# A change to a kernel

A Trainium2 kernel in raw Bass. Each change is traced through the code before it is run; then its result is given, and at the end why.

## The inputs

From the reference program:

~~~python
D_MODEL = 1024
BATCH = 1
SEQ = 256
DEPTH = 1
HEAD_DIM = 128
DSA_HEADS = 4
MOBA_HEADS = 4
IDX_HEADS = 8
IDX_DIM = 64
DSA_TOPK_MAX = 256
MOBA_BLOCK = 256
MOBA_TOPK = 3
D_FF = -(-8 * D_MODEL // 768) * 256
ROPE_THETA = 10000.0
EPS = 1e-6
NEG = -1e30
DSA_Q_BLOCK = 128
MOBA_Q_BLOCK = 32
DSA_W = DSA_HEADS * HEAD_DIM
MOBA_W = MOBA_HEADS * HEAD_DIM
IN_SIZES = (DSA_W, DSA_W, DSA_W, IDX_HEADS * IDX_DIM, IDX_DIM, IDX_HEADS,
            MOBA_W, MOBA_W, MOBA_W, D_MODEL, D_MODEL)
IN_W = sum(IN_SIZES)
N_MOD = 6
DEPTH_2 = 2
N_A_LAYERS = DEPTH_2 // 2
N_B_LAYERS = DEPTH_2 - N_A_LAYERS
D_FF_2 = 2816
CONV_WIDTH = 3
N_HEADS = 16
HEAD_DIM_2 = D_MODEL // N_HEADS
N_KV_GROUPS = 4
HEADS_PER_GROUP = N_HEADS // N_KV_GROUPS
CMP_BLOCK = 32
CMP_STRIDE = 16
CMP_HIDDEN = 4 * HEAD_DIM_2
SEL_BLOCK = 64
N_SELECT = 16
WINDOW = 512
N_BRANCH = 3
N_KV_SLOTS = 6
QUERY_CHUNK = 32
FORCE_SCORE = 1e9
MASK_SCORE = -1e30
_drawn_inputs = setup_inputs
def setup_inputs(seed=0):
    out = dict(first_inputs(seed))
    for name, value in second_inputs(seed + 1).items():
        if name != "x":
            out[name + "_2"] = value
    return out
def setup_inputs(seed=0):
    import zlib
    import numpy as np
    out = dict(_drawn_inputs(seed))
    spreads = {}
    factors = {'g_mix_norm': 3.996,
     'g_ffn_norm': 2.802,
     'g_q_dsa': 8.0,
     'g_k_dsa': 8.0,
     'g_q_moba': 8.0,
     'g_k_moba': 8.0,
     'ffn_norm_2': 4.331,
     'kv_norm_2': 8.0,
     'cmp_pos_2': 3.219,
     'cmp_b1_2': 61.434,
     'k_norm_2': 8.0,
     'q_norm_2': 8.0}
    for name, (base, spread) in spreads.items():
        noise = np.random.default_rng([zlib.crc32(name.encode()), seed]).standard_normal(out[name].shape)
        drawn = base * np.exp(spread * noise) if base else spread * noise
        out[name] = __import__('jax').numpy.asarray(drawn.astype(out[name].dtype))
    for name, factor in factors.items():
        out[name] = (out[name] * factor).astype(out[name].dtype)
    return out
~~~

## The kernel

This version passes the check below. Parts that the changes do not touch are left out, as marked.

~~~python
from contextlib import ExitStack
import numpy as np
import concourse.bass as bass
from concourse import mybir
ALU = mybir.AluOpType
ACT = mybir.ActivationFunctionType
F32 = mybir.dt.float32
F32R = mybir.dt.float32r
BF16 = mybir.dt.bfloat16
AX = mybir.AxisListType
P = 128
T = 256
TT = T // P
D = 1024
KT = D // P
FF = 2816
GC = 256
NJ = FF // GC
UNIT = 2048
RING = 3
EARLY = 6
EARLY_MODS = (2, 0, 3)
SIDE_MODS = (4, 5, 6)
SIDE = 2
LATE_MODS = (9, 10, 11)
LATE_AT = 100
LATE_BUFFER = (0, 1, 0, 1, 2, 3)
FIRST_PAIR = (2, 1, 2, 1, 2)
HD = 128
NH = 4
IH, ID = 8, 64
TOPK = 64
NQ, DH, NG = 16, 64, 4
CB, CS = 32, 16
NC = (T - CB) // CS + 1
EPS = 1e-6
NEG = -1e30
TAKEN = -3e38
HI_SCALE = (IH ** -0.5) * (ID ** -0.5)
C_ID, C_SEL, C_COSH, C_SINH = 0, 128, 256, 512
C_COSI, C_SINI, C_MASK, C_CM, C_CV, C_END = 768, 896, 1024, 1280, 1312, 1344
# ... lines 42 to 61 left out
NSA_STEPS = [(g, qt) for g in range(NG) for qt in range(TT)]
def nsa_units(step):
    return [(br, kt) for br in range(2) for kt in range(NSA_STEPS[step][1] + 1)]
THIRD = {("bb", 1): -1, ("qg", 1): -2}
def pair_no(pi):
    return 2 if pi < 0 else pi % 2
def slot_step(c):
    return [step for step in range(len(NSA_STEPS)) for _ in nsa_units(step)][c]
def make_plan():
    plan, units = [], []
    def add(kind, **a):
        item = dict(a, kind=kind)
        plan.append(item)
        return item
    def lin(stage, chunk, parts, before_evac=()):
        for part in range(parts):
            add("lin", stage=stage, chunk=chunk, part=part, parts=parts, unit=len(units))
            units.append((stage, chunk, part))
        plan.extend(before_evac)
        add("evac", stage=stage, chunk=chunk)
    def tgroup(stage, n, **a):
        return [dict(a, kind="tp", stage=stage, g=g) for g in range(n)]
    def ffn(f, stage, norm, then=None):
        body = add("ffn", f=f, stage=stage, norm=norm, unit=len(units) - 2)
        for j in range(NJ + 1):
            if 0 < j < NJ:
                units.extend([(stage, j, 0), (stage, j, 1)])
            if j > 0:
                units.append((stage + "_d", j - 1, 0))
        for q in range(4):
            if q == 3 and then:
                plan.extend(tgroup("norm", 2, norm=then))
            add("dn", of=body, q=q)
    def norm_rest(n):
        plan.extend(tgroup("norm", 4, norm=n)[2:])
        add("square")
    def begin_glu(stage, norm, pair=0, inside=None, frees=None):
        u = len(units)
        units.extend([(stage, 0, 0), (stage, 0, 1)])
        add("gu", unit=u, sub=0, pair=pair, frees=frees)
        norm_rest(norm) if inside is None else plan.extend(inside)
        add("gu", unit=u, sub=1, pair=pair)
    def lin_out(stage, then, inside=()):
        part(stage, 0, 0, 2, inside=inside)
        part(stage, 0, 1, 2)
        plan.extend(evac(stage, 0))
        add("lin", stage=stage, chunk=1, part=0, parts=2, unit=len(units))
        units.append((stage, 1, 0))
        by_token_tile(stage, 1, 1, 2, between=tgroup("norm", 2, norm=then))
    def nsa_attention():
        pairs = 2 * len(NSA_STEPS)
        def pair(i):
            a = [dict(kind="nexp", pair=i)] if i >= 0 else []
            a += [dict(kind="nscale", pair=i - 1)] if i >= 1 else []
            return a + [dict(kind=kind, pair=i + 1) for kind in ("nq", "nmax") if i + 1 < pairs]
        def pn(step):
            unit = sum(len(nsa_units(i)) for i in range(step))
            return [dict(kind="tp", stage="pn", g=0, c=unit + n_, step=step, br=br, kt=kt, last=(br, kt) == nsa_units(step)[-1])
                    for n_, (br, kt) in enumerate(nsa_units(step))]
        def one(kind, **a):
            return [dict(a, kind=kind)]
        def pc(tt):
            return one("tp", stage="pc", g=0, c=tt, tt=tt)
        part("gn", 0, 0, 1, [evac("gn"), tgroup("qn", 2, c=0), one("then split", unit=len(units) - 1), one("tp", stage="gnt", g=0)])
        part("qg", 1, 0, 2, inside=[one("nsa", c=0) + pair(-1), pair(0)])
        part("qg", 1, 1, 2, [pn(0), evac("qg", 1)], [pair(1), pair(2)], held=True)
        plan.extend(pair(3) + tgroup("qn", 2, c=1) + one("qss"))
        plan.extend(pair(4) + one("csq") + pn(1))
        plan.extend(pair(5) + one("nsa", c=1) + one("cs", tt=0))
        plan.extend(pair(6) + one("cse", tt=0) + one("cs2", tt=0) + one("cs", tt=1) + hold(5, 5) + pn(2))
        plan.extend(pair(7) + pc(0) + one("cse", tt=1) + one("cs2", tt=1) + one("nv", step=0))
        plan.extend(pair(8) + hold(4, 5) + pc(1) + one("nv", step=1) + one("nout", step=0) + pn(3))
        plan.extend(pair(9) + one("nv", step=2) + one("nout", step=1))
        plan.extend(pair(10) + one("nv", step=3) + pn(4) + one("nout", step=2))
        plan.extend(pair(11) + one("nout", step=3) + one("nv", step=4))
        plan.extend(pair(12) + pn(5) + one("nout", step=4))
        plan.extend(pair(13) + one("nv", step=5))
        plan.extend(pair(14) + pn(6) + one("nout", step=5))
        part("wo", 0, 0, 2, [pair(15), one("nv", step=6)], held=True)
        early = one("then split", unit=len(units) + 2 - RING)
        part("wo", 1, 0, 2, inside=[one("nscale", pair=15) + one("nout", step=6) + early, pn(7)], held=True)
        plan.extend(one("nv", step=7) + one("nout", step=7))
        add("then split", unit=len(units) + 2 - RING)
        part("wo", 0, 1, 2, [evac("wo", 0)])
        by_token_tile("wo", 1, 1, 2, between=tgroup("norm", 2, norm=8))
    def norm(n, plain):
        if plain:
            plan.extend(tgroup("norm", 4, norm=n))
            add("square")
        else:
            add("square")
            add("scale_x", norm=n)
            plan.extend(tgroup("normf", 4, norm=n))
    def attention(items):
        steps = []
        for i in range(len(items) + 2):
            s = []
            if i < len(items):
                s += [dict(items[i], kind="qk"), dict(items[i], kind="sm")]
            if 1 <= i <= len(items):
                s.append(dict(items[i - 1], kind="tp", stage="p", g=0))
            if i >= 2:
                s.append(dict(items[i - 2], kind="pv"))
            steps.append(s)
        return steps
    def by_token_tile(stage, chunk, number, parts, between=(), behind=(), last=False):
        u = len(units)
        units.append((stage, chunk, number))
        for tt in range(TT):
            add("lin", stage=stage, chunk=chunk, part=number, parts=parts, unit=u, sub=tt, subs=TT, by_tt=True)
            add("evac", stage=stage, chunk=chunk, tt=tt)
            if tt == 0:
                plan.extend(between)
        plan.extend(behind)
        if not last:
            add("then split", unit=u)
    def part(stage, chunk, number, parts, after=(), inside=(), held=False, pieces=False):
        subs = len(inside) if inside else 1
        for q in range(subs):
            add("lin", stage=stage, chunk=chunk, part=number, parts=parts, unit=len(units), sub=q, subs=subs)
            if inside:
                plan.extend(inside[q])
            if pieces:
                add("then piece", unit=len(units) - 1, q=q)
        units.append((stage, chunk, number))
        for a in after:
            plan.extend(a)
        if not held:
            add("then split", unit=len(units) - 1)
    def kvt(c, n):
        return [dict(kind="tp", stage="kvt", g=g, c=c) for g in range(n)]
    def evac(stage, chunk=0):
        return [dict(kind="evac", stage=stage, chunk=chunk)]
    def hold(times, at):
        return [dict(kind="hold", times=times, at=at)]
    def mod(m, half):
        return [dict(kind="mod", m=m, half=half)]
    def mod_load(m):
        return mod(m, 0) + mod(m, 1)
    def mod_row(m, half):
        return [dict(kind="tp", stage="mrow", g=m, c=half)]
    def mod_rows(m):
        return mod_row(m, 0) + mod_row(m, 1)
    def mod_row2(m):
        return [dict(kind="tp", stage="mrow2", g=m)]
    def mod_sum(m):
        return [dict(kind="tp", stage="mod", g=m)]
    def topk(tt, piece):
        return [dict(kind="topk", tt=tt, piece=piece)]
    def spread(steps, parts):
        n = 4 * parts
        quarters = [sum(steps[k * len(steps) // n:(k + 1) * len(steps) // n], []) for k in range(n)]
        return [quarters[4 * p_:4 * p_ + 4] for p_ in range(parts)]
# ... lines 215 to 221 left out
    plan.extend(mod_rows(2) + xt[:2] + mod_sum(2) + xt[2:] + mod_rows(0) + mod_sum(0) + mod_a[:1])
    add("then split", unit=-RING)
    plan.extend(xh[:2] + mod_load(3) + mod_load(1) + mod_rows(3))
    part("qi", 0, 0, 2, [mod_sum(1), [dict(kind="warm", times=10)], mod_a[1:], [dict(kind="then split", unit=1 - RING)], xh[2:]],
         [mod_sum(3) + mod_row(1, 0), mod_row(1, 1)])
    part("qi", 0, 1, 2, [evac("qi"), mod(4, 0)])
    part("ki", 0, 0, 1, [mod_row(4, 0), evac("ki"), mod(4, 1)])
    part("qb", 0, 0, 2, [mod_row(4, 1), [dict(kind="kir")], mod(5, 0)], [[dict(kind="tp", stage="kiu", g=0)], []])
    part("qb", 0, 1, 2, [mod_sum(4), tgroup("qi", 2), tgroup("ki", 1), mod_row(5, 0), evac("qb"), mod(5, 1)])
    part("kb", 0, 0, 2, [mod_row(5, 1), mod(6, 0)])
    part("kb", 0, 1, 2, [mod_sum(5), tgroup("qb", 2), mod_row(6, 0), evac("kb"), mod(6, 1)], [index[0], [], index[1], index[2]])
    rot = [[dict(kind="rot", tt=tt)] for tt in range(TT)] + [[dict(kind="rot scale")]]
    part("vb", 0, 0, 2, [mod_row(6, 1)], [[], index[3], index[4], index[5] + rot[0]])
    part("vb", 0, 1, 2, [mod_sum(6), evac("vb")], [rot[1], index[6], index[7], rot[2]])
    steps = attention([dict(b="moba", h=h, tt=tt) for h in range(NH) for tt in range(TT)])
    inside = spread(steps, 4)
    part("ga", 0, 0, 2, [topk(0, 0)], [tgroup("kb", 2) + inside[0][0]] + inside[0][1:])
    part("ga", 0, 1, 2, [evac("ga"), topk(0, 1)], inside[1])
    part("ga", 1, 0, 2, [topk(0, 2)], inside[2])
    part("ga", 1, 1, 2, [evac("ga", 1), topk(0, 3), mod(7, 0)], inside[3])
    part("qa", 0, 0, 2, [mod_row(7, 0), mod(7, 1), topk(1, 0)])
    part("qa", 0, 1, 2, [mod_row(7, 1), evac("qa"), mod(8, 0)])
    part("ka", 0, 0, 2, [mod_sum(7), mod_row(8, 0), mod(8, 1), topk(1, 1)])
    part("ka", 0, 1, 2, [tgroup("qa", 2), mod_row(8, 1), evac("ka")])
    part("va", 0, 0, 2, [mod_sum(8), topk(1, 2), topk(1, 3)])
    part("va", 0, 1, 2, [tgroup("ka", 2), evac("va")], held=True)
    steps = attention([dict(b="dsa", h=h, tt=tt) for h in range(NH) for tt in range(TT)])
    inside = spread(steps, 3)
    part("gb", 0, 0, 2, [], inside[0], held=True, pieces=True)
    part("gb", 0, 1, 2, [evac("gb")], inside[1], held=True, pieces=True)
    part("gb", 1, 0, 2, [tgroup("o", 4)[:2]], inside[2], pieces=True)
    part("gb", 1, 1, 2, [evac("gb", 1), tgroup("o", 4)[2:]])
    add("sigmoid")
    part("bb", 0, 0, 1, [mod_load(9)])
    part("ba", 0, 0, 1, [evac("bb", 0)])
    part("bb", 1, 0, 1, [mod_row2(9), evac("ba", 0), mod_sum(9), evac("bb", 1), tgroup("merged", 4)[:2]])
    add("mod_a", norm=1, half=0)
    by_token_tile("ba", 1, 0, 1, behind=mod_load(10))
    part("out1", 0, 0, 2, [mod_load(11)], [tgroup("merged", 4)[2:], []])
    part("out1", 0, 1, 2, [evac("out1", 0)])
    part("out1", 1, 0, 2)
    by_token_tile("out1", 1, 1, 2, last=True)
    add("square")
    add("scale_x", norm=1)
    plan.extend(mod_row2(10) + mod_row2(11) + mod_sum(10) + mod_sum(11))
    plan.extend(tgroup("normf", 4, norm=1)[:2] + hold(3, 4))
    begin_glu("f0", 1, FIRST_PAIR[0], tgroup("normf", 4, norm=1)[2:])
    add("then split", unit=len(units) - 3)
    ffn(0, "f0", 1, then=2)
    begin_glu("f1", 2, FIRST_PAIR[1], frees=3)
    ffn(1, "f1", 2, then=3)
    begin_glu("cv", 3)
    conv = [[dict(kind="conv", g=g)] for g in range(4)]
    glu_t = [dict(kind="gt", j=j) for j in range(4)]
    add("then split", unit=len(units) - 2)
    add("gp", j=0, half=1, unit=len(units) - 1)
    for j in range(1, 4):
# ... lines 279 to 286 left out
    part("cb", 1, 0, 2)
    plan.extend(tgroup("cb", 4)[:2])
    by_token_tile("cb", 1, 1, 2)
    lin_out("co", 4, [tgroup("cb", 4)[2:], []])
    begin_glu("f2", 4, FIRST_PAIR[2])
    ffn(2, "f2", 4, then=5)
    part("kv", 0, 0, 2, inside=[tgroup("norm", 4, norm=5)[2:] + [dict(kind="square")], []])
    part("kv", 0, 1, 2)
    plan.extend(evac("kv", 0))
    part("kv", 1, 0, 2)
    part("kv", 1, 1, 2, [kvt(0, 4), evac("kv", 1)])
    part("kv", 2, 0, 2)
    part("kv", 2, 1, 2, [evac("kv", 2)], [tgroup("norm", 4, norm=6)[:2], []])
    begin_glu("f3", 6, FIRST_PAIR[3], tgroup("norm", 4, norm=6)[2:] + [dict(kind="square")])
    ffn(3, "f3", 6, then=7)
    add("xp", unit=len(units) - 1)
    part("cm", 0, 0, 2, [tgroup("norm", 4, norm=7)[2:]])
    part("cm", 0, 1, 2, [evac("cm", 0)])
    part("cm", 1, 0, 2)
    part("cm", 1, 1, 2, [evac("cm", 1)], [[dict(kind="tp", stage="hc", g=0, c=0)], []])
    part("qg", 0, 0, 2, [[dict(kind="square")]], [[dict(kind="cmp", s=0)], [dict(kind="tp", stage="hc", g=0, c=1)],
                                                  [dict(kind="tp", stage="kc", g=0)], [dict(kind="cmp", s=1)]])
    part("qg", 0, 1, 2, [evac("qg", 0)], held=True)
    nsa_attention()
    begin_glu("f4", 8, FIRST_PAIR[4])
    ffn(4, "f4", 8)
    full, s = [], 0
    def split(upto):
        nonlocal s
        while s <= upto and s < len(units):
            full.append(dict(kind="split", unit=s))
            s += 1
    for item in plan:
        if item["kind"] == "then split":
            split(item["unit"] + RING)
            continue
        if item["kind"] == "then piece":
            u = item["unit"] + RING
            if item["q"] == 0:
# ... lines 326 to 330 left out
        if item["kind"] == "lin" and "sub" not in item:
            split(item["unit"] + RING)
        if item["kind"] == "gp":
            split(item["unit"] + RING)
        if item["kind"] == "ffn":
            n = 3 * NJ
# ... lines 337 to 339 left out
    def number(key, n=1):
        count[key] = count.get(key, 0) + n
        return count[key] - n
    raw, issue = {}, []
    unit_raw, pair_after, pi_of = {}, {}, {}
    def transfer(*entry):
        if entry[0] == "mod" and entry[1] in LATE_MODS:
            r = -LATE_AT - number("late")
        elif entry[0] == "mod" and entry[1] in SIDE_MODS:
            r = -1 - number("side")
        else:
            r = number("early") if entry[0] == "mod" and entry[1] in EARLY_MODS else EARLY + number("ring")
        raw[r] = entry
        issue.append(r)
        return r
    last_p = None
    for item in full:
        k = item["kind"]
        item["n"] = number("kind " + k)
        if k == "split" or (k == "piece" and item["q"] == 0):
            unit_raw[item["unit"]] = transfer("unit", item["unit"])
        if k == "mod":
            item["raw"] = transfer("mod", item["m"], item["half"])
        if k == "lin" and item["part"] == 0 and item.get("sub", 0) == 0:
            if (item["stage"], item["chunk"]) in (("cm", 0), ("qg", 0), ("wo", 0)) and count["pi"] % 2:
                number("pi")
            if item["stage"] == "bb" and item["chunk"]:
# ... lines 367 to 374 left out
        if k == "evac":
# ... lines 376 to 380 left out
            if st in ("qi", "qb", "kb", "qa", "ka"):
                item["rope"] = number("rope")
            if st in ("qb", "kb", "qa", "ka", "qg") or (st == "kv" and item["chunk"]):
                item["nq"] = number("nq")
        if k == "cmp" and item["s"] == 0:
            item["nq"] = number("nq")
        if k == "tp":
            item["tg"] = number("tg")
            if item["stage"] == "mrow":
# ... lines 390 to 396 left out
            if item["stage"] == "p":
                last_p = item["tg"], count.get("it tp", 0)
        if k == "ffn":
            item["tg"], item["hl"], item["gi"] = number("tg", NJ), number("hl", NJ), number("gi", NJ)
# ... lines 401 to 408 left out
        if k == "gt":
            item["tg"], item["gi"] = number("tg"), count["gi"] - 1
        if k in ("gu", "ffn", "nsa"):
            item["pairs_before"] = [count.get(f"pair{q}", 0) for q in range(2)]
        if k in ("qk", "sm", "pv") or (k == "tp" and item["stage"] == "p"):
            item["it"] = number("it " + k)
    find, made = {}, {}
    for item in full:
        k, st = item["kind"], item.get("stage")
        if k == "tp" and st in ("mrow", "mrow2"):
            find["of", item["g"]] = item["of"]
        if k == "tp" and st == "mod":
            find["sum of", find["of", item["g"]]] = item["tg"]
        if k == "tp":
            key = item["it"] if st == "p" else (item["c"], item["g"]) if "c" in item else item["g"]
            find["tg", st, key] = item["tg"]
            if st == "pn" and item["last"]:
                find["tg", "step", item["step"]] = item["tg"]
            if st in ("norm", "normf", "o", "merged", "cb"):
                made = dict(made, **{str(2 * item["g"] + q): ("tp", item["tg"]) for q in range(2)})
        if k == "xh":
            made = dict(made, **{str(2 * item["g"] + q): ("xh", item["g"]) for q in range(2)})
        if k == "evac" and (st == "qg" or (st == "kv" and item["chunk"])):
            find["nq", st, item["chunk"]] = item["nq"]
        if k == "lin":
# ... lines 434 to 447 left out
def turn(r):
    return (r - EARLY) // RING + 1
PAIRED = ("norm", "normf", "o", "merged")
def two_block_program(nc, A, out):
    plan, units, raws, issue, unit_raw, find, pair_after, freed = make_plan()
    def rows(w):
        return w.rearrange("(k p) n -> p k n", p=P)
# ... lines 455 to 460 left out
    def unit_source(u):
        stage, c, part = units[u]
        ks = slice(4 * part, 4 * part + 4)
        if stage in in_at:
# ... lines 465 to 468 left out
        if stage in plain:
# ... lines 470 to 472 left out
        if stage == "cv":
            v = rows(A["conv_w_in_2"][0])[:, ks, D:3 * D].rearrange("p k (s n) -> p k s n", s=2)
            return v[:, :, :, GC * c:GC * c + GC], UNIT
        if stage == "qg":
            return rows(A["nsa_w_qg_2"][0])[:, ks, 512 * c:512 * c + 512], UNIT
        if stage == "gn":
            return rows(A["nsa_w_qg_2"][0])[:, :, D:D + 48], KT * 48
        if stage == "cm":
# ... lines 481 to 485 left out
    with ExitStack() as ctx:
        def sb(name, shape, dt=F32):
            return ctx.enter_context(nc.sbuf_tensor(name, [P, *shape], dt))
        sems = {}
        def sem(name):
            if name not in sems:
                sems[name] = ctx.enter_context(nc.semaphore(name))
            return sems[name]
# ... lines 494 to 530 left out
        def carve(*shape):
            n = int(np.prod(shape))
            v = arena[:, used[0]:used[0] + n]
            used[0] += n
            assert used[0] <= arena_size, (used[0], arena_size)
            if len(shape) == 1:
                return v
            names = "abcd"[:len(shape)]
            return v.rearrange(f"p ({' '.join(names)}) -> p {' '.join(names)}",
                               **{k: s for k, s in zip(names[1:], shape[1:])})
# ... lines 541 to 603 left out
        v_bd = carve(NG, 256)
        gn = carve(TT, 48)
        q_n = carve(8, T)
        pqn = kv_d_flat[:, 0:1024].rearrange("p (t n) -> p t n", t=TT)
        pc_s = carve(16, 16)
        pc = carve(NQ, 32)
        pc_t = arena[:, 0:TT * 512].rearrange("p (t g q) -> p t g q", t=TT, g=NG)
        small = carve(64)
# ... lines 612 to 616 left out
        bank = [ctx.enter_context(nc.psum_tensor(f"bank{b}", [P, 512], F32)) for b in range(8)]
        def mask_of(item):
            if item["b"] == "dsa":
                return mask_d[:, item["tt"], 0:P * (item["tt"] + 1)]
            return const[:, C_MASK + P * (1 - item["tt"]):C_MASK + 2 * P]
        def wait_group(eng, tg):
            eng.wait_ge(sem(f"t_free{tg % 2}"), tg // 2 + 1)
        def wait_operand(eng, made):
            if made[0] == "xh":
                eng.wait_ge(sem("xh_done"), made[1] + 1)
            else:
                wait_group(eng, made[1])
        def wait_bank(eng, tg):
            if tg >= 2:
                eng.wait_ge(sem(f"t_free{tg % 2}"), tg // 2)
        def wait_pair(eng, pi):
            eng.wait_ge(sem(f"pair_free{pair_no(pi)}"), pair_after[pi])
        def wait_product(eng, stage, chunk):
            eng.wait_ge(sem("unit_used"), find["unit", stage, chunk] + 1)
        def act_group(item, jb):
            return item["tg"] + jb + (len(item["keys"]) if jb >= 2 else 0)
        def glu_bank(f, jb, tt):
            return bank[tt if jb else 2 * FIRST_PAIR[f] + tt]
# ... lines 640 to 642 left out
        def unit_view(ring, u, shape):
            v = ring[:, u % RING, 0:int(np.prod(shape))]
            names = "abc"[:len(shape)]
            return v.rearrange(f"p ({' '.join(names)}) -> p {' '.join(names)}",
                               **{k: s for k, s in zip(names[1:], shape[1:])})
        def unit_size(u):
            return unit_source(u)[1]
        class Tick:
            def __init__(self, eng, name):
                self.eng, self.sem, self.count = eng, sem(name), 0
            def __call__(self, ins):
                ins.then_inc(self.sem, 1)
                self.count += 1
                return self.count
            def wait(self, n=None):
                self.eng.wait_ge(self.sem, self.count if n is None else n)
            def step(self, ins):
                self(ins)
                self.wait()
        def ffn_loop():
            return 3, 3
# ... lines 664 to 666 left out
            def fill(slot, words, src):
                v, full = raw[:, slot, 0:words], sem(f"raw_full{slot}")
                if len(src.shape) == 3:
                    sp.dma_start(v.rearrange("p (k n) -> p k n", k=src.shape[1]), src).then_inc(full, 32)
                    return
                v = v.rearrange("p (k s n) -> p k s n", k=src.shape[1], s=2)
                for half_ in range(2):
                    sp.dma_start(v[:, :, half_, :], src[:, :, half_, :]).then_inc(full, 16)
# ... lines 675 to 742 left out
        def _(pool):
            tick = Tick(pool, "pool_tick")
            def inverse_root(dst, src, width, scale, done):
                tick.step(pool.tensor_scalar(src, src, 1.0 / width, EPS, ALU.mult, ALU.add))
                n = dst.free_size() if callable(dst.free_size) else dst.free_size
                hv = half[0:dst.shape[0], 0:n]
                if len(dst.shape) == 3:
                    hv = hv.rearrange("p (a b) -> p a b", a=dst.shape[1])
                ins = pool.tensor_tensor(dst, src, hv, ALU.pow)
                if scale != 1.0:
                    tick.step(ins)
                    ins = pool.tensor_scalar(dst, dst, scale, None, ALU.mult)
                ins.then_inc(sem(done), 1)
            tick.step(pool.memset(half[:, :], -0.5))
            for item in plan:
# ... lines 758 to 768 left out
                if k == "evac" and item["stage"] == "kv" and item["chunk"]:
                    pool.wait_ge(sem("qss_ready"), item["nq"] + 1)
                    at = slice(NG * (item["chunk"] - 1), NG * item["chunk"])
                    inverse_root(qr[:, :, at], qss[:, :, at], DH, 1.0, "qr_ready")
                if k == "evac" and item["stage"] == "qg":
                    pool.wait_ge(sem("qss_ready"), item["nq"] + 1)
                    c = item["chunk"]
# ... lines 776 to 779 left out
                if k == "lin" and item["stage"] == "kv" and item["chunk"] == 0 and item["part"] == 0 and item["sub"] == 0:
# ... lines 781 to 785 left out
                    pool.memset(v_bd, 0.0)
                    pool.memset(pc, 0.0)
                    pool.memset(kc_bd, 0.0)
                    pool.memset(hc_p, 0.0).then_inc(sem("zeros_ready"), 1)
        @block.scalar
        def _(act):
# ... lines 792 to 801 left out
            assert at == P
            def split(u, r, gate):
                act.wait_ge(sem(f"raw_full{r % RING}"), 32 * turn(r))
                if gate is not None:
                    act.wait_ge(sem("unit_used"), gate)
                words = unit_size(u)
                act.activation(w_hi[:, u % RING, 0:words], raw[:, r % RING, 0:words], ACT.Copy)\
                   .then_inc(sem("hi_ready"), 1)
            for item in plan:
                k = item["kind"]
                if k == "init":
                    act.wait_ge(sem("c_t_done"), 1)
                    act.activation(c_act[:, :, :], bank[5][:, 0:KT].unsqueeze(2).to_broadcast([P, KT, 32]), ACT.Silu)\
                       .then_inc(sem("c_ready"), 1)
                if k == "split":
                    u = item["unit"]
                    split(u, unit_raw[u], u - RING + 1 if u >= RING else None)
                if k == "piece":
                    u, q = item["unit"], item["q"]
# ... lines 821 to 839 left out
                if k == "square" and after_norm:
                    u = after_norm.pop()
                    split(u, unit_raw[u], u - RING + 1)
                if k == "xh":
                    g = item["g"]
# ... lines 845 to 853 left out
                if k == "xh" and g == 1:
                    for i, g in enumerate(("g_q_dsa", "g_k_dsa", "g_q_moba", "g_k_moba")):
                        act.dma_start(gains[:, i, :], A[g].to_broadcast([P, HD])).then_inc(sem("gains_full"), 16)
                    act.dma_start(const[:, C_COSH:], A["const"][:, C_COSH:]).then_inc(sem("tables_full"), 16)
                if k == "tp":
                    st, tg, g = item["stage"], item["tg"], item["g"]
                    b = bank[6 + tg % 2]
                    if st in PAIRED or st in ("qi", "qb", "kb", "qa", "ka", "ki", "kiu", "gnt", "kvt", "qn", "hc", "kc", "pc") or \
                            (st == "mrow" and item["c"] == 0) or st == "mrow2" or \
                            (st == "p" and item["it"] % 2 == 0) or (st == "pn" and item["c"] % 2 == 0):
                        act.wait_ge(sem("t_done"), tg + 1)
                    free = sem(f"t_free{tg % 2}")
# ... lines 866 to 891 left out
                    elif st == "kiu":
                        act.activation(kiw[:, :, :], b[:, 0:2 * P].rearrange("p (t n) -> p t n", t=TT)[:, :, 0:72], ACT.Copy)\
                           .then_inc(free, 1)
                    elif st == "gnt":
                        act.wait_ge(sem("rstd_ready"), 8)
                        for tt in range(TT):
                            ins = act.activation(gn[:, tt, :], b[:, P * tt:P * tt + 48], ACT.Sigmoid, scale=rstd[:, tt:tt + 1])
                        ins.then_inc(free, 1)
                    elif st == "qi":
# ... lines 901 to 904 left out
                    elif st == "kvt":
# ... lines 906 to 908 left out
                        act.activation(x2[64:128, s_, g0:g0 + 2, 0:T - 1], bv[64:128, :, 1:T], ACT.Copy)\
                           .then_inc(free, 1)
                    elif st == "qn":
                        m = 4 * item["c"] + 2 * g
                        act.activation(q_n[:, m:m + 2, :].rearrange("p a b -> p (a b)"), b[:, :], ACT.Copy)\
# ... lines 914 to 925 left out
                    elif st == "kc":
# ... lines 927 to 930 left out
                        ins.then_inc(free, 1)
                    elif st == "pc":
                        act.activation(pc_t[:, item["tt"]].rearrange("p a b -> p (a b)"), b[:, :], ACT.Copy).then_inc(free, 1)
                    elif st == "pn" and item["c"] % 2 == 0:
                        if item["c"] >= 8:
                            act.wait_ge(sem("nv_done"), slot_step(item["c"] - 8) + 1)
# ... lines 937 to 940 left out
                if k == "evac":
# ... lines 942 to 991 left out
                    elif st == "cm":
                        act.activation(hc[0:60], b[0][0:60, 0:256], ACT.Gelu_apprx_tanh).then_inc(free, 1)
                    elif st == "gn":
                        act.activation(gn_t[0:48, :], b[0][0:48, 0:T], ACT.Copy).then_inc(free, 1)
                    elif st == "qg":
                        act.wait_ge(sem("rstd_ready"), 8)
                        if c:
                            act.wait_ge(sem("qss_ready"), item["nq"])
                            act.wait_ge(sem("t_done"), find["tg", "qn", (0, 1)] + 1)
                        for tt in range(TT):
                            ins = act.activation(pqn[:, tt, :], b[tt][:, :], ACT.Copy, scale=rstd[:, tt:tt + 1])
# ... lines 1003 to 1005 left out
                if k == "qss":
                    wait_pair(act, find["pi", "qg", 1])
                    for tt in range(TT):
                        act.activation(junk[:, tt * 512:(tt + 1) * 512], pqn[:, tt, :], ACT.Square).then_inc(sem("qsq_done"), 1)
# ... lines 1010 to 1036 left out
                if k == "nexp":
# ... lines 1038 to 1049 left out
                    ins.then_inc(sem("nexp_done"), 1)
                if k == "nout":
                    step = item["step"]
                    g, qt = NSA_STEPS[step]
# ... lines 1054 to 1056 left out
                if k == "xp":
# ... lines 1058 to 1060 left out
                    u = after_norm.pop()
                    split(u, unit_raw[u], u - RING + 1)
                if k == "gp" and item["half"]:
                    j = item["j"]
# ... lines 1065 to 1081 left out
                        def next_split(q):
                            u = item["unit"] + (2 + 3 * (jb - 1) if jb else 0) + q + RING
                            if u >= len(units) or u < item["have"]:
                                return
                            split_at(u)
                        def split_at(u):
                            act.wait_ge(sem(f"raw_full{unit_raw[u] % RING}"), 32 * turn(unit_raw[u]) + two(32))
                            act.wait_ge(sem("unit_used"), u - RING + 1 + two(3))
                            act.activation(w_hi[:, u % RING, :], raw[:, unit_raw[u] % RING, :], ACT.Copy)\
                               .then_inc(sem("hi_ready"), 1)
                        def key_copies(c):
                            for a in item["keys"] if jb == 2 else ():
                                if a["c"] == c:
                                    act.wait_ge(sem("t_done"), a["tg"] + 1)
                                    act.activation(kn_t[:, c - 1, 2 * a["g"]:2 * a["g"] + 2, :].rearrange("p a b -> p (a b)"),
                                                   bank[6 + a["tg"] % 2][:, :], ACT.Copy).then_inc(sem(f"t_free{a['tg'] % 2}"), 1)
# ... lines 1098 to 1129 left out
        def _(dve):
            tick = Tick(dve, "dve_tick")
            updates, after_norm, after_update = [0], [], []
            def lo_split(u, r, two=lambda a: 0):
                dve.wait_ge(sem("hi_ready"), u + 1 + two(3))
                words = unit_size(u)
                dve.tensor_tensor(w_lo[:, u % RING, 0:words], raw[:, r % RING, 0:words],
                                  w_hi[:, u % RING, 0:words].bitcast(F32), ALU.subtract).then_inc(sem("raw_done"), 1)
            def rope(dst, src, cos, sin, heads, w, done=None):
                n = heads * w
                s3 = src.rearrange("p (h w) -> p h w", h=heads)
                a3 = rope_a[:, 0:n].rearrange("p (h w) -> p h w", h=heads)
                b3 = rope_b[:, 0:n].rearrange("p (h w) -> p h w", h=heads)
                def over(t):
                    return t.unsqueeze(1).to_broadcast([P, heads, t.shape[-1]])
                tick(dve.tensor_tensor(a3, s3, over(cos), ALU.mult))
                tick(dve.tensor_tensor(b3[:, :, 0:w // 2], s3[:, :, w // 2:w], over(sin[:, 0:w // 2]), ALU.mult))
                tick.step(dve.tensor_tensor(b3[:, :, w // 2:w], s3[:, :, 0:w // 2], over(sin[:, w // 2:w]), ALU.mult))
                ins = dve.tensor_tensor(dst, rope_a[:, 0:n], rope_b[:, 0:n], ALU.add)
                tick.step(ins) if done is None else ins.then_inc(sem(done), 1)
            def update(tt, nb, src, how):
                xv = x[:, tt, 512 * nb:512 * nb + 512]
                if how == "half":
                    ins = dve.scalar_tensor_tensor(xv, src, 0.5, xv, ALU.mult, ALU.add)
                elif how == "one":
                    ins = dve.tensor_tensor(xv, src, xv, ALU.add)
                else:
# ... lines 1157 to 1164 left out
            def keys(c):
                dve.wait_ge(sem("qr_ready"), find["nq", "kv", c] + 1)
                if c == 2:
                    dve.wait_ge(sem("t_done"), find["tg", "kvt", (0, 3)] + 1)
                for tt in range(TT):
                    kv3 = kps[c - 1][:, tt, :].rearrange("p (g w) -> p g w", g=NG)
                    tick.step(dve.tensor_tensor(kv3, kv3, qr[:, tt, NG * (c - 1):NG * c].unsqueeze(2).to_broadcast([P, NG, DH]), ALU.mult))
                    for dup in range(2):
                        ins = dve.tensor_tensor(kds[c - 1][:, tt, :, dup, :], kv3, kg[:, c, :].unsqueeze(1).to_broadcast([P, NG, DH]), ALU.mult)
                        ins.then_inc(sem("kd_done"), 1) if tt and dup else tick(ins)
            def compressed_operand():
                wait_group(dve, find["tg", "kvt", (0, 2)])
                wait_group(dve, find["tg", "kvt", (0, 3)])
                for s_ in range(2):
                    pos = cols1[:, 96 + 16 * s_:96 + 16 * s_ + 16]
                    for g in range(NG):
                        xv = x2[:, s_, g, :].rearrange("p (n a) -> p n a", a=CS)
                        for e in range(2):
                            dst = xpf[:, s_, 8 * e:8 * e + 8, NC * g:NC * g + NC].rearrange("p k n -> p n k")
                            ins = dve.tensor_tensor(dst, xv[:, e:e + NC, 0:CS:2],
                                                    pos[:, 8 * e:8 * e + 8].unsqueeze(1).to_broadcast([P, NC, 8]), ALU.add)
                            ins.then_inc(sem("xp_full"), 1) if g == NG - 1 and e else tick(ins)
            def compressed_operand_lo(s_):
                dve.wait_ge(sem("xp_hi_ready"), s_ + 1)
                dve.tensor_tensor(blocks[s_][1].rearrange("p a b -> p (a b)"), xpf[:, s_].rearrange("p a b -> p (a b)"),
                                  blocks[s_][0].rearrange("p a b -> p (a b)").bitcast(F32), ALU.subtract)\
                   .then_inc(sem("xp_ready"), 1)
            def wait_rows(item, st, c):
                if item.get("tt") == 0:
                    dve.wait_ge(sem("half_done"), item["half"] + 1)
                else:
                    wait_product(dve, st, c)
            for item in plan:
                k = item["kind"]
                if k == "square" and after_norm:
                    u = after_norm.pop()
                    lo_split(u, unit_raw[u])
                if k == "split":
                    lo_split(item["unit"], unit_raw[item["unit"]])
                if k == "piece":
# ... lines 1205 to 1232 left out
                if k == "scale_x":
                    dve.wait_ge(sem("rstd_ready"), item["norm"] + 1)
                    for tt in range(TT):
                        ins = dve.tensor_scalar(o1[:, tt, :], x[:, tt, :], rstd[:, tt:tt + 1], None, ALU.mult)
                        ins.then_inc(sem("xn_ready"), 1)
                if k == "tp":
                    st, tg, g = item["stage"], item["tg"], item["g"]
                    b = bank[6 + tg % 2]
# ... lines 1241 to 1285 left out
                    if st == "p" and item["it"] % 2:
                        n = P * (item["tt"] + 1)
                        dve.wait_ge(sem("t_done"), tg + 1)
                        dve.tensor_copy(pt_s[:, item["it"] % 2, 0:n], b[:, 0:n]).then_inc(free, 1)
                    if st == "pn" and item["c"] % 2:
                        dve.wait_ge(sem("t_done"), tg + 1)
                        if item["c"] >= 8:
# ... lines 1293 to 1312 left out
                if k == "evac":
# ... lines 1314 to 1328 left out
                    elif st in ("out1", "co", "wo"):
                        for tt in range(TT) if "tt" not in item else [item["tt"]]:
                            wait_rows(item, st, c)
                            update(tt, c, b[tt][:, :], 0 if st == "out1" else "one")
                    elif st in ("qb", "kb", "qa", "ka"):
                        gi = ("qa", "ka", "qb", "kb").index(st)
# ... lines 1335 to 1399 left out
                if k == "qss":
                    dve.wait_ge(sem("qr_ready"), find["nq", "qg", 0] + 1)
                    for tt in range(TT):
                        dve.wait_ge(sem("qsq_done"), tt + 1)
# ... lines 1404 to 1446 left out
                if k == "nsa":
                    h8 = slice(8 * item["c"], 8 * item["c"] + 8)
                    dve.wait_ge(sem("qr_ready"), find["nq", "qg", item["c"]] + 1)
                    dve.tensor_scalar(rqp[:, :, h8], rqn[:, :, h8], -1.0, None, ALU.mult).then_inc(sem("rqp_ready"), 1)
                if k == "nmax":
# ... lines 1452 to 1461 left out
                if k == "nscale":
# ... lines 1463 to 1466 left out
                    if item["pair"] == 0:
                        wait_group(dve, find["tg", "gnt", 0])
                    tick.step(dve.reciprocal(rc[:, c:c + 4], sm[:, c:c + 4]))
                    gate = gn[:, qt, :].rearrange("p (h j) -> p h j", j=3)[:, 4 * g + 2 * half_:4 * g + 2 * half_ + 2, 1:3]
# ... lines 1471 to 1495 left out
                if k == "cs2":
# ... lines 1497 to 1500 left out
                    if tt:
                        dve.wait_ge(sem("t_done"), find["tg", "pc", (0, 0)] + 1)
                    tick.step(dve.tensor_reduce(small[:, 16:32], v, AX.X, ALU.add))
                    tick.step(dve.reciprocal(small[:, 32:48], small[:, 16:32]))
# ... lines 1505 to 1544 left out
                        def next_lo(q):
                            u = item["unit"] + (2 + 3 * (jb - 1) if jb else 0) + q + RING
                            if u >= len(units) or u < item["have"]:
                                return
                            lo_split(u, unit_raw[u], two)
# ... lines 1550 to 1587 left out
        def _(pe):
            def free_pairs(item, pairs=(0, 1)):
                for q in pairs:
                    if item["pairs_before"][q]:
                        pe.wait_ge(sem(f"pair_free{q}"), item["pairs_before"][q])
            def three(dst, hi, lo, whi, wlo, start, stop):
                pe.matmul(dst, hi, whi, start=start, stop=False)
                pe.matmul(dst, hi, wlo, start=False, stop=False)
                return pe.matmul(dst, lo, whi, start=False, stop=stop)
            def glu_unit(u, half_, need=None, two=lambda a: 0, kks=range(4), pair=0):
                pe.wait_ge(sem("raw_done"), u + 1 + two(3))
                for kk in kks:
                    kt = 4 * half_ + kk
                    if need is not None and kt % 2 == 0:
                        wait_operand(pe, need[str(kt)])
                    wv = [r_[:, u % RING, 512 * kk:512 * kk + 512] for r_ in (w_hi, w_lo)]
                    for tt in range(TT):
                        ins = three(bank[2 * pair + tt][:, :], h_hi[:, kt, tt * P:(tt + 1) * P], h_lo[:, kt, tt * P:(tt + 1) * P],
                                    wv[0], wv[1], kt == 0, kt == KT - 1)
                return ins
            def down_product(u, fb, kk, nb, tt, start, stop):
                at = D * kk + 512 * nb
                return three(bank[2 + 2 * tt + nb][:, :], f_hi[:, fb, kk, tt * P:(tt + 1) * P], f_lo[:, fb, kk, tt * P:(tt + 1) * P],
                             w_hi[:, u % RING, at:at + 512], w_lo[:, u % RING, at:at + 512], start, stop)
            def glu_transposes(tg, gi, two=lambda a: 0, one=0):
                if tg >= 2:
                    pe.wait_ge(sem(f"t_free{tg % 2}"), tg // 2 + one)
                for tt in range(TT):
                    pe.wait_ge(sem("act_ready"), 2 * gi + tt + 1 + two(2))
                    for kk in range(2):
                        ins = pe.transpose(bank[6 + tg % 2][:, kk * T + tt * P:kk * T + (tt + 1) * P],
                                           glu_a[:, tt, kk * P:(kk + 1) * P], ident)
                ins.then_inc(sem("t_done"), 1)
            for item in plan:
# ... lines 1622 to 1705 left out
                if k == "tp":
# ... lines 1707 to 1783 left out
                    elif st == "qn":
                        wait_pair(pe, find["pi", "qg", item["c"]])
                        for kk in range(2):
                            for tt in range(TT):
# ... lines 1788 to 1824 left out
                if k == "qk":
# ... lines 1826 to 1835 left out
                    lhs, rhs = q_t[:, h, tt * P:(tt + 1) * P], k_t[:, h, 0:n]
                    pe.matmul(bank[4 + it % 2][:, 0:n], lhs, rhs, start=True, stop=True).then_inc(sem("qk_done"), 1)
                if k == "pv":
                    it, tt, h = item["it"], item["tt"], item["h"]
# ... lines 1840 to 1857 left out
                if k == "csq":
                    wait_group(pe, find["tg", "kc", 0])
                    for g in range(2):
                        wait_group(pe, find["tg", "qn", (1, g)])
                    pe.wait_ge(sem("v_bd_ready"), 1)
                    pe.wait_ge(sem("kc_ready"), 1)
# ... lines 1864 to 1875 left out
                if k == "nq":
# ... lines 1877 to 1879 left out
                    if half_ == 0 and qt == 0:
                        wait_group(pe, find["tg", "qn", (g // 2, g % 2)])
                    if item["pair"] >= 2:
                        pe.wait_ge(sem("nexp_done"), item["pair"] - 1)
# ... lines 1884 to 1887 left out
                    for j in (2 * half_, 2 * half_ + 1):
                        pe.matmul(bank[j][:, 0:2 * n].rearrange("p (b n) -> p b n", b=2)[:, :, n - P:n], eye_h[:, :], mask_h[:, :, :],
                                  start=False, stop=True).then_inc(sem("nq_done"), 1)
                if k == "nv":
                    step = item["step"]
# ... lines 1893 to 1896 left out
                    if step >= 2:
                        pe.wait_ge(sem("nout_done"), step - 1)
                    wait_group(pe, find["tg", "pc", (qt, 0)])
                    last = find["tg", "step", step]
                    units_ = nsa_units(step)
# ... lines 1902 to 1927 left out
                    def key_transposes(c):
                        for a in item["keys"]:
                            if a["c"] == c:
                                wait_bank(pe, a["tg"])
                                pe.wait_ge(sem("kd_done"), c)
                                for kk in range(2):
                                    for tt in range(TT):
                                        at = T * kk + P * tt
                                        ins = pe.transpose(bank[6 + a["tg"] % 2][:, at:at + P],
                                                           kds[c - 1][:, tt, 2 * a["g"] + kk, :, :].rearrange("p a b -> p (a b)"), ident)
                                ins.then_inc(sem("t_done"), 1)
# ... lines 1939 to 1985 left out
_INS = ["x", "c", "w_mod", "b_mod", "g_mix_norm", "g_ffn_norm", "w_in", "g_q_dsa", "g_k_dsa", "g_q_moba", "g_k_moba",
# ... lines 1987 to 1989 left out
def kernel(**inputs):
# ... lines 1991 to 1996 left out
    for name in _INS:
        a = _np.ascontiguousarray(inputs[name])
        arrays[f"in_{name}_dram"] = a
        args[name] = nc.dram_tensor(f"in_{name}_dram", a.shape, _mybir.dt.from_np(a.dtype), kind="ExternalInput").ap()
    arrays["const_dram"] = constant_table()
    args["const"] = nc.dram_tensor("const_dram", (P, C_END), F32, kind="ExternalInput").ap()
    out = nc.dram_tensor("out_0_dram", (T, D), F32, kind="ExternalOutput").ap()
# ... lines 2004 to 2007 left out
~~~

## The check

Each version is built for the chip and then run in the instruction-level simulator with its race detector on. The run must end, and the outputs must be finite and agree with the reference within bounds. A version can fail by a data race, a semaphore race, a deadlock, NaN or inf, wrong values, a read of memory that it has not written, or a refusal by the build. The simulator fills memory that was never written with NaN and refuses most reads of bytes that still belong to an earlier tile. The race detector takes semaphore waits and drains, with what follows from them, as order. Queue order serves between TensorE's matmuls and transposes, except in the row-tile case below; on another engine it does not order a compute instruction's write after an earlier compute instruction's read, whatever the distance. It also counts as data races, when nothing orders them, two engines on one PSUM bank and 32-partition quadrant, reads included; two matmuls from different row tiles of one tiling mode into one bank and quadrant; and two Pool instructions in which different Q7 cores both read or both write the same 16 partitions, the cores being counted from each operand's start partition. A wait on an engine's compute instruction covers its earlier compute instructions. Most reads of SBUF or PSUM bytes last written under another tensor's name are refused, padding included.

## Change 1, to the kernel above

~~~diff
--- before.py
+++ after.py
@@ -122,17 +122,18 @@
             return [dict(a, kind=kind)]
         def pc(tt):
             return one("tp", stage="pc", g=0, c=tt, tt=tt)
-        part("gn", 0, 0, 1, [evac("gn"), tgroup("qn", 2, c=0), one("then split", unit=len(units) - 1), one("tp", stage="gnt", g=0)])
-        part("qg", 1, 0, 2, inside=[one("nsa", c=0) + pair(-1), pair(0)])
+        wo_split = [one("then split", unit=len(units) + i) for i in range(2)]
+        part("gn", 0, 0, 1, [evac("gn"), tgroup("qn", 2, c=0), one("tp", stage="gnt", g=0)], held=True)
+        part("qg", 1, 0, 2, inside=[one("nsa", c=0) + pair(-1), pair(0)], held=True)
         part("qg", 1, 1, 2, [pn(0), evac("qg", 1)], [pair(1), pair(2)], held=True)
         plan.extend(pair(3) + tgroup("qn", 2, c=1) + one("qss"))
         plan.extend(pair(4) + one("csq") + pn(1))
         plan.extend(pair(5) + one("nsa", c=1) + one("cs", tt=0))
         plan.extend(pair(6) + one("cse", tt=0) + one("cs2", tt=0) + one("cs", tt=1) + hold(5, 5) + pn(2))
         plan.extend(pair(7) + pc(0) + one("cse", tt=1) + one("cs2", tt=1) + one("nv", step=0))
-        plan.extend(pair(8) + hold(4, 5) + pc(1) + one("nv", step=1) + one("nout", step=0) + pn(3))
+        plan.extend(pair(8) + wo_split[0] + hold(4, 5) + pc(1) + one("nv", step=1) + one("nout", step=0) + pn(3))
         plan.extend(pair(9) + one("nv", step=2) + one("nout", step=1))
-        plan.extend(pair(10) + one("nv", step=3) + pn(4) + one("nout", step=2))
+        plan.extend(pair(10) + wo_split[1] + one("nv", step=3) + pn(4) + one("nout", step=2))
         plan.extend(pair(11) + one("nout", step=3) + one("nv", step=4))
         plan.extend(pair(12) + pn(5) + one("nout", step=4))
         plan.extend(pair(13) + one("nv", step=5))
~~~

### Trace

1. The hunk, line by line.
- `wo_split` is new: two "then split" items, `unit=len(units) + i`, evaluated before `gn` is appended.
- The `gn` part loses `one("then split", unit=len(units) - 1)` from its `after` list, and becomes `held=True`, which drops its closing split.
- `qg` chunk 1 part 0 becomes `held=True`, so its closing split goes too.
- `wo_split[0]` goes in after `pair(8)`, and `wo_split[1]` after `pair(10)`.
- Touched: the order of weight splits, hence `w_hi`, `w_lo`, the `raw` slots, and `hi_ready`, `raw_done`, `unit_used`.

2. Unit numbers. Let U be `len(units)` on entry to `nsa_attention`. Then qg(0,0)=U-2, qg(0,1)=U-1, gn=U, qg(1,0)=U+1, qg(1,1)=U+2, wo(0,0)=U+3, wo(1,0)=U+4, wo(0,1)=U+5, wo(1,1)=U+6. A "then split" with unit v runs `split(item["unit"] + RING)`, so it emits every missing split up to v+3.

3. Splits in the old order. Closing qg(0,0) gives v=U-2, which reaches U+1. qg(0,1) is held. The item inside gn's `after` list is evaluated before the call, so v=U-1 and it reaches U+2. Closing gn reaches U+3, and closing qg(1,0) reaches U+4. Five units U..U+4 are thus prepared before the held qg(1,1) begins.

4. Splits in the new order. Closing qg(0,0) still reaches U+1. Neither qg(0,1), gn nor qg(1,0) emits anything. `wo_split[0]` has v=U and reaches U+3, emitting U+2 and U+3 after `pair(8)`. `wo_split[1]` has v=U+1 and emits U+4. The two names match the wo units, but unit U+2 belongs to qg(1,1), whose product stands before `pair(3)`.

5. Does another path emit split U+2 earlier? The rule `item["kind"] == "lin" and "sub" not in item` does not apply, since `part` always writes `sub=q`. `gp` and `ffn` items lie outside this stretch. The ffn before `cm` prepares at most the three units after its last one, L: in its loop `next_split` adds `RING`. cm takes L+1..L+4, qg(0,0) is L+5=U-2, so U+2 is L+9, beyond that reach. The "then piece" body is partly left out, but only `gb` uses `pieces=True`. Nothing earlier covers U+2.

6. What does the product of U+2 need? TensorE must read `w_hi` and `w_lo` in slot (U+2)%3. Completion of a split is `raw_done`, raised by `lo_split` on VectorE after `hi_ready` reaches U+3. The printed form of the consumer's wait is `pe.wait_ge(sem("raw_done"), u + 1 + two(3))`, here U+3. The body for `lin` is among the left-out lines; the passing ring discipline depends on such a wait. With only U..U+1 split, `raw_done` stands at U+2.

7. Can ScalarE reach the moved split while TensorE waits? Between the qg(1,1) product and `wo_split[0]`, ScalarE's stream has pn(0). Its first item has c=0, which is even, so `act.wait_ge(sem("t_done"), tg + 1)` applies. That `t_done` comes from a TensorE transpose placed after the stuck product in the same plan. ScalarE therefore stops at pn(0) at the latest; its split U+2 is many items further on. The cycle is: TensorE product U+2 -> `raw_done` U+3 -> VectorE `lo_split` -> `hi_ready` U+3 -> ScalarE split U+2 -> `t_done` of pn(0) -> TensorE after product U+2.

8. Could VectorE break the cycle? `lo_split(item["unit"], ...)` first waits `hi_ready >= u + 1`, and its own plan position is also after `pair(8)`. It cannot supply the value.

9. The other moved splits. Gate for U+3 is `unit_used >= U+1`, meaning gn is used; gate for U+4 is U+2, meaning qg(1,0). Both products precede the new places, and wo(0,0) comes after `pair(14)`, so these two moves would be sound in themselves. The `early` item still has v=U+4+2-3=U+3, reaching U+6, with gates U+3 and U+4; both are met before it. The raw ring only refills later. No new buffer, shape or bank appears.

10. Weighing. The deferral of the two wo units is harmless, but the removed inner split was the one that prepared qg(1,1). Its replacement stands behind work which depends on that product. The cycle depends on program order alone, so every schedule meets it, before any value reaches the output. An unseen link is the `lin` wait on `raw_done`. The forecast is that the run stops in a deadlock.

Verdict before the run: it deadlocks (chance of passing: 3 in 100).

### Result

The version deadlocked.

~~~text
DeadlockException: Deadlock detected!
simulate(): machine quiescent with 22 timeline(s) still parked — deadlock:
  core 0 I-2247: parked on SemWait { wait: SyncWait { sync_type: semaphore, id: 164, ant_name: Some("nmax_ready"), wait_mode: sem_ge_imm, wait_value: Some(3), wait_reg: None }, receive_overhead_ns: 4 }
  core 0 I-4073: parked on SemWait { wait: SyncWait { sync_type: semaphore, id: 187, ant_name: Some("nq_done"), wait_mode: sem_ge_imm, wait_value: Some(5), wait_reg: None }, receive_overhead_ns: 7 }
[cut]
~~~

## Trying a fix

Step 7 found it: split U+2 stands behind its product. Pair 2's `nq` follows the first piece of that product, which likely explains I-4073 parked on `nq_done` 5 and I-2247 on `nmax_ready` 3. The message is cut. Removing gn's inner "then split" set it off.

~~~diff
--- before.py
+++ after.py
@@ -124,5 +124,5 @@
             return one("tp", stage="pc", g=0, c=tt, tt=tt)
         wo_split = [one("then split", unit=len(units) + i) for i in range(2)]
-        part("gn", 0, 0, 1, [evac("gn"), tgroup("qn", 2, c=0), one("tp", stage="gnt", g=0)], held=True)
+        part("gn", 0, 0, 1, [evac("gn"), tgroup("qn", 2, c=0), one("then split", unit=len(units) - 1), one("tp", stage="gnt", g=0)], held=True)
         part("qg", 1, 0, 2, inside=[one("nsa", c=0) + pair(-1), pair(0)], held=True)
         part("qg", 1, 1, 2, [pn(0), evac("qg", 1)], [pair(1), pair(2)], held=True)
~~~

The restored item has unit U-1 and reaches U+2, with gate `unit_used >= U`, already met by qg(0,1) before gn. `wo_split` then emits only U+3 and U+4, before wo(0,0), so the deferral stays. The new risk is that the two later splits no longer give early waits on gn and qg(1,0), over which some left-out access may have been ordered. The evacuations have their own product waits, so a pass is likely. Chance of passing: 88 in 100.

The patched version passed the check.

The pass confirms that preparing U+2 before its product ends the deadlock, with both `wo_split` items kept; the patched version was not run on a chip. The patch cures the fault: it moves one split back and gives up only that split's deferral. That `nmax` and `nexp` of pair 2 are the parked waits, and that the evacuations have their own product waits, rests partly on left-out lines. Removing gn's inner "then split" did not set the deadlock off alone: the closing splits of gn and qg(1,0), dropped by the same change, reach U+3 and U+4, and either would have emitted U+2 before qg(1,1). Keeping either would also end this cycle, but would take back the deferral of U+3 or of both wo units. By the printed plan, the restored item could also stand later, just before the qg(1,1) part; neither was run.

## Why change 1 failed

The deciding rule comes from the code: each engine follows plan order, so a unit's split must stand before any ScalarE or VectorE wait that needs TensorE past that unit's product. Before the change, gn's inner "then split" was the item that first emitted U+2, in time for this. A chip would hang too: the Trainium skill's page "Debugging Trainium Hangs" names an unsatisfiable set of semaphore waits as a cause (not run).

The trace in hindsight. The forecast of a deadlock was right. Step 4 decided it, by finding that U+2 is emitted only after `pair(8)`; step 5 ruled out an earlier source.

Steps 7 and 8 hold: the likely first stops, `nexp` and `nmax` of pair 2, come ahead of pn(0) and `lo_split` and close the same cycle.

Step 6 rested on the left-out `lin` wait, and the deadlock supports it. Step 9's claim that the two wo moves are sound is borne out: the patched version keeps both `wo_split` items and passes.

To carry over. When a cumulative "split up to v+RING" item is moved or dropped, list which unit each remaining item first emits, and check that it stands in the plan before any ScalarE or VectorE wait that depends on TensorE getting past that unit's product. A place before the product is the simple way to meet this.
